# Hybrid layer with two gated FFNs around a convolution and recurrent mixer

A Trainium2 kernel in Tile, and a series of changes to it. Each change is traced through the code, then its result is given.

Each large product splits both operands into a high and a low `F32R` part, and a `Pair` object forms two weight tiles' worth of output from seven Winograd-style products over half blocks. A task list gives each step a load, a prep and a run part; loads and preps are issued ahead by `AHEAD_LOAD` and `AHEAD_PREP`, and every `mm3` ends in `tick()`, which paces the functions queued with `later`. Activation blocks live in 56 slots of `xp`, weights in `wp`, and product temporaries in tag `t` of each scope's pool (tag `halo` in the mixer scope). The mixer scope interleaves generators: chunk builds, triangular solves, scans, and the z and convolution units, which stage results through DRAM tiles. Tile derives semaphores from tile accesses, and order rests mainly on data dependences, on when each slot is given back and on the kernel's `keep_in_program_order` calls.

## The inputs

The reference program's inputs, by name, type and shape:

~~~text
x: float32 [1, 1024, 1024]
ffn1_norm: float32 [1, 1024]
ffn1_w_in: float32 [1, 1024, 5632]
ffn1_w_out: float32 [1, 2816, 1024]
mix_norm: float32 [1, 1024]
w_mix_in: float32 [1, 1024, 3592]
conv_short_w: float32 [1, 3, 512]
conv_out_norm: float32 [1, 512]
gdn_conv_w: float32 [1, 4, 1536]
gdn_A_log: float32 [1, 4]
gdn_dt_bias: float32 [1, 4]
gdn_out_norm: float32 [1, 128]
w_mix_out: float32 [1, 1024, 1024]
ffn2_norm: float32 [1, 1024]
ffn2_w_in: float32 [1, 1024, 5632]
ffn2_w_out: float32 [1, 2816, 1024]
final_norm: float32 [1024]
~~~

## The kernel

This version passes the check below. Parts that the changes do not touch are left out, as marked.

~~~python
from contextlib import ExitStack
import concourse.bass as bass
import concourse.tile as tile
from concourse import mybir
from concourse._compat import with_exitstack
F32 = mybir.dt.float32
F32R = mybir.dt.float32r
AF = mybir.ActivationFunctionType
ALU = mybir.AluOpType
P = 128
D = 1024
T = 1024
KT = D // P
KH = KT // 2
HALF = 512
NH = T // HALF
FF = 2816
NJ = FF // P
NK = NJ // 2
HEADS = 4
C = 128
NCH = T // C
CPH = NCH // NH
EPS = 1e-6
SLOTS = 56
RAWS = 8
WBUFS = 7
TEMPS = 16
AHEAD_PREP, AHEAD_LOAD = 4, 9
BLK = 32
NB = C // BLK
PACE = (2.7, 2.05)
EARLY = 5
C_ID, C_LE, C_GT, C_ONE = 0, 128, 256, 384
C_IND = 512
C_PN = C_IND + 2
C_PP = C_PN + 8
NCONST = C_PP + 8
V_N = {"ffn1": 0, "mix": 8, "ffn2": 16, "final": 24}
V_CS = 32
V_CO = V_CS + 12
V_GC = V_CO + 4
V_AL = V_GC + 48
V_DT = V_AL + 4
V_GN = V_DT + 4
NVEC = V_GN + 1
# ... lines 47 to 65 left out
):
    nc = tc.nc
    PS = bass.MemoryType.PSUM
    const = ctx.enter_context(tc.tile_pool(name="const", bufs=1))
    dram = ctx.enter_context(tc.tile_pool(name="dram", bufs=1, space=bass.MemoryType.DRAM))
    wp = ctx.enter_context(tc.tile_pool(name="wp", bufs=1))
    xp = ctx.enter_context(tc.tile_pool(name="xp", bufs=1))
    def slot(dt, name):
        return xp.tile([P, HALF], dt, name=name, tag="s", bufs=SLOTS)
    def raw_tile(name="raw"):
        return wp.tile([P, HALF], F32, name=name, tag="raw", bufs=RAWS)
    def tt_tile(name):
        return wp.tile([P, HALF], F32, name=name, tag="tt", bufs=4)
# ... lines 79 to 88 left out
    def wsplit(src):
        return split(src, lambda dt, name: wp.tile([P, HALF], dt, name=name, tag=name, bufs=WBUFS), ("whi", "wlo"))
    def pool_tt(out, in0, in1, op):
        tc.keep_in_program_order(nc.gpsimd.tensor_tensor(out=out, in0=in0, in1=in1, op=op))
    tasks, done_to = [], [0, 0, 0]
    def task(run=None, prep=None, load=None):
        tasks.append((load, prep, run))
    def run_tasks(to=None, between=None):
        to = len(tasks) if to is None else to
        while done_to[2] < to:
# ... lines 99 to 110 left out
    def psum(tag="ps"):
        bufs = {"ps": 8, "mm": 4, "aux": 4}[tag]
        return scope["ps"].tile([P, 512], F32, name=f"ps_{tag}", tag=tag, bufs=bufs)
    def temp4(dt, name):
        return scope["temp"](dt, name)
    def temp(dt, name):
        return temp4(dt, name)[:, 3:HALF + 3]
    vs = const.tile([P, NVEC], F32, name="vs")
    nc.scalar.dma_start(out=vs, in_=vec)
    cs = const.tile([P, NCONST], F32, name="cs")
    nc.scalar.dma_start(out=cs, in_=cst)
    early = const.tile([P, 1], F32, name="early")
# ... lines 123 to 131 left out
    def vcol(i):
        return vs[:, i:i + 1]
    def heads(ap):
        return ap.rearrange("p (h i) -> p h i", h=HEADS)
    def over_heads(ap):
        return ap.unsqueeze(1).broadcast_to([ap.shape[0], HEADS, ap.shape[1]])
    def along(ap, n=P):
        return ap.unsqueeze(2).broadcast_to([P, ap.shape[1], n])
    count, queue = [0], []
    def later(n, f):
        queue.append((count[0] + n, f))
    def tick():
# ... lines 144 to 148 left out
    def mm3(ps, whi, wlo, xhi, xlo, start, stop):
# ... lines 150 to 152 left out
        tick()
    def prod(ps, w, xs, start):
        for k in range(KH):
            ks = slice(k * P, (k + 1) * P)
            mm3(ps, w[0][:, ks], w[1][:, ks], xs[k][0], xs[k][1], start and k == 0, k == KH - 1)
    class Norm:
        def __init__(self, hh, bank="ps"):
            self.hh, self.acc, self.rb, self.bank, self.waiting = hh, None, None, bank, []
# ... lines 161 to 167 left out
        def factor(self, total):
            ms = const.tile([P, 4], F32, name="ms", tag="ms", bufs=2)
            nc.vector.tensor_scalar(out=ms, in0=total, scalar1=1.0 / D, scalar2=EPS, op0=ALU.mult, op1=ALU.add)
            self.rs = const.tile([P, 4], F32, name="rs", tag="rs", bufs=4)
            nc.gpsimd.tensor_tensor(out=self.rs, in0=ms, in1=pneg[:, 0:4], op=ALU.pow)
        def reduce(self):
            cp = psum(self.bank)
            for b in range(4):
# ... lines 176 to 179 left out
        def by_tokens(self, src):
            tot = const.tile([P, 8], F32, name="tot", tag="tot", bufs=2)
# ... lines 182 to 185 left out
            both = const.tile([P, 4], F32, name="both", tag="both", bufs=2)
# ... lines 187 to 196 left out
        def after(self, n, m):
            later(n, self.reduce)
            later(n + m, self.spread)
        def then(self, f):
            if self.rb is None:
                self.waiting.append(f)
            else:
                f()
# ... lines 205 to 209 left out
        def gain(self, d):
            return vcol(self.g + d)
# ... lines 212 to 215 left out
        def split1(self, d):
            self.b["A11" if d < KH else "A12"][d % KH] = split(self.h[0][d], slot)
# ... lines 218 to 223 left out
        def sums(self, part, rb):
            h, b = self.h, self.b
            if part == 0:
                for k in range(KH):
                    s1, s2 = h[1][k], h[0][k]
                    nc.vector.tensor_tensor(out=s1, in0=s1, in1=rb, op=ALU.mult)
                    nc.vector.tensor_tensor(out=s2, in0=s2, in1=s1, op=ALU.subtract)
                    b["S1"][k] = split(s1, slot)
                    b["nS2"][k] = split(s2, slot)
            if part == 1:
                for k in range(KH):
                    a22, s2 = h[1][k + KH], h[0][k]
                    nc.vector.scalar_tensor_tensor(out=a22, in0=a22, scalar=self.gain(k + KH), in1=rb,
                                                   op0=ALU.mult, op1=ALU.mult)
                    s4 = temp(F32, "s4")
                    self.s4.append(s4)
                    pool_tt(s4, h[0][k + KH], s2, ALU.add)
                    nc.vector.tensor_tensor(out=s2, in0=s2, in1=a22, op=ALU.add)
                    b["S3"][k] = split(s2, slot)
            if part == 2:
                for k in range(KH):
                    b["A22"][k] = split(h[1][k + KH], slot)
                for k in range(KH):
                    b["S4"][k] = split(self.s4[k], slot)
    class Pair:
        def __init__(self, x, srcs, first, done):
            self.x, self.srcs, self.first, self.done = x, srcs, first, done
            self.r, self.t, self.w, self.pinned = {}, {}, {}, False
        def get(self, *names):
            for n in names:
                row, col_ = int(n[1]) - 1, int(n[2]) - 1
                self.r[n] = load(self.srcs[col_][:, row * HALF:(row + 1) * HALF])
        def ready(self, n, src=None):
            self.w[n] = wsplit(self.r[n] if src is None else src)
        def tsum(self, n, p, q, op):
            self.t[n] = tt_tile(n)
            pool_tt(self.t[n], p, q, op)
            self.ready(n, self.t[n])
# ... lines 262 to 270 left out
        def run_p2(self):
            prod(self.x_ps, self.w.pop("B21"), self.x.b["A12"], False)
            self.done("C11", self.first(self.x_ps))
        def head1(self):
            return self.run_p1, lambda: self.ready("B11"), lambda: self.get("B11")
        def head2(self):
            return self.run_p2, lambda: self.ready("B21"), lambda: self.get("B21")
        def both(self, k):
            if k == 0:
                self.z, self.y = psum(), psum()
            ks = slice(k * P, (k + 1) * P)
            for ps, t, s in ((self.z, "T1", "S1"), (self.y, "T2", "nS2")):
                w = self.w[t]
                mm3(ps, w[0][:, ks], w[1][:, ks], *self.x.b[s][k], k == 0, k == KH - 1)
            if k == KH - 1:
                self.w.pop("T1"), self.w.pop("T2")
                self.u2 = temp4(F32, "u2")
                nc.vector.tensor_tensor(out=self.u2[:, 3:HALF + 3], in0=self.y, in1=self.p1[:, 3:HALF + 3], op=ALU.add)
        def body(self):
            r, t = self.r, self.t
            def inner(a):
                return a[:, 3:HALF + 3]
            def prep_p6():
                t["T1"] = tt_tile("T1")
                pool_tt(t["T1"], r["B12"], r["B11"], ALU.subtract)
                self.tsum("T2", t["T1"], r["B22"], ALU.subtract)
            def run_p6():
                self.y = psum()
                prod(self.y, self.w.pop("T2"), self.x.b["nS2"], True)
                self.u2 = temp4(F32, "u2")
                nc.vector.tensor_tensor(out=inner(self.u2), in0=self.y, in1=inner(self.p1), op=ALU.add)
            def run_p5():
                self.z = psum()
                prod(self.z, self.w.pop("T1"), self.x.b["S1"], True)
            def run_p7():
                prod(self.y, self.w.pop("T3"), self.x.b["S3"], False)
                c = temp4(F32, "c22")
                nc.vector.tensor_tensor(out=inner(c), in0=self.y, in1=inner(self.p1), op=ALU.add)
                nc.vector.tensor_tensor(out=inner(c), in0=self.z, in1=inner(c), op=ALU.add)
                self.done("C22", c)
            def run_p4():
                prod(self.y, self.w.pop("T4"), self.x.b["A22"], False)
                nc.vector.tensor_tensor(out=inner(self.p1), in0=self.y, in1=inner(self.p1), op=ALU.add)
                self.done("C21", self.p1)
            def run_p3():
                prod(self.z, self.w.pop("B22"), self.x.b["S4"], False)
                nc.vector.tensor_tensor(out=inner(self.u2), in0=self.z, in1=inner(self.u2), op=ALU.add)
                self.done("C12", self.u2)
            yield run_p6, prep_p6, lambda: self.get("B11", "B12", "B22")
            yield run_p5, lambda: self.ready("T1", t["T1"])
            yield run_p7, lambda: self.tsum("T3", r["B22"], r["B12"], ALU.subtract)
            yield run_p4, lambda: self.tsum("T4", r["B21"], t["T2"], ALU.add), lambda: self.get("B21")
            yield run_p3, lambda: self.ready("B22")
    def all_pairs(pairs, x, norm2, between={}):
        norm2.then(lambda: x.sums(0, norm2.rb))
        for a in (0, 2):
            products = list(zip(*(p.body() for p in pairs[a:a + 2])))
            if a == 0:
                for one, two in zip(*products[:2]):
                    task(None, one[1], one[2])
                    task(None, two[1])
                for k in range(KH):
                    task(lambda k=k: [p.both(k) for p in pairs[:2]])
            for n, two in enumerate(products):
                if a == 0 and n == 1:
                    task(lambda: norm2.then(lambda: x.sums(2, norm2.rb)),
                         lambda: norm2.then(lambda: x.sums(1, norm2.rb)))
                if a > 0 or n > 1:
                    for t in two:
                        task(*t)
            if a in between:
                task(between[a])
        for i in range(4, len(pairs)):
            body = list(pairs[i].body())
            if EARLY <= i + 1 < len(pairs):
                body[2:2] = [pairs[i + 1].head1()]
                body[4:4] = [pairs[i + 1].head2()]
            for t in body:
                task(*t)
    def gate_pair(x, w_in, j, gs, store):
        t = {}
        def first(ps):
            c = temp4(F32, "c11")
            nc.scalar.activation(out=c[:, 3:HALF + 3], in_=ps, func=AF.Silu)
            return c
        def done(n, tile_):
# ... lines 357 to 360 left out
            if other in t:
                hf = 0 if n in ("C11", "C12") else 1
                g = t["C12"] if hf == 0 else t["C22"]
                nc.vector.tensor_tensor(out=g, in0=g, in1=t["C21" if hf else "C11"], op=ALU.mult)
                gs[j, hf] = g
                store(j, hf)
        return Pair(x, (w_in[j, 0], w_in[j, 1]), first, done)
    G_BLOCKS = ("A11", "A12", "A22", "S1", "nS2", "S3", "S4")
    def ffn_in(x, norms, w_in, name, start=None):
        gs = {}
        g_dr = {n: [dram.tile([P, HALF], F32, name=f"{name}{n}{k}") for k in range(NK)] for n in G_BLOCKS}
        def put(n, k, g):
            nc.sync.dma_start(out=g_dr[n][k], in_=g)
        def store(j, hf):
            k = j // 2
            if hf == 0:
                put("A11" if j % 2 == 0 else "A12", k, gs[j, 0])
            elif j % 2:
                put("A22", k, gs[j, 1])
            if j % 2 and (j, 0) in gs and (j, 1) in gs:
                a11, a12, a21, a22 = gs[j - 1, 0], gs[j, 0], gs[j - 1, 1], gs[j, 1]
                s = {}
                def make(n, p, q, op):
                    s[n] = temp(F32, n)
                    pool_tt(s[n], p, q if q is not None else s[{"nS2": "S1", "S4": "nS2"}[n]],
                            op)
                    put(n, k, s[n])
                for i, args in enumerate((("S1", a21, a22, ALU.add), ("nS2", a11, None, ALU.subtract),
                                          ("S3", a11, a21, ALU.subtract), ("S4", a12, None, ALU.add))):
                    later(8 + 5 * i, lambda args=args: make(*args))
        pairs = [gate_pair(x, w_in, j, gs, store) for j in range(NJ)]
        if start is None:
            early_heads(pairs[:EARLY])
# ... lines 394 to 396 left out
        return g_dr
    def early_heads(pairs):
        for p in pairs:
            task(*p.head1())
        for p in pairs:
            task(*p.head2())
    def ffn_out(acc, fill, g_dr, w_out, t1_done, t2_done, by_tile=False):
        tsum = {}
        rows = {"B11": (0, 0), "B12": (0, 1), "B21": (1, 0), "B22": (1, 1)}
        def get(n, k):
            row, c = rows[n]
            return load(w_out[2 * k + row][:, c * HALF:(c + 1) * HALF])
        def step(banks, a, b, k, start, held=None):
# ... lines 410 to 418 left out
            def ready():
                if b == "B11":
                    tsums("T1", r["B12"], r["B11"], ALU.subtract)
                if b == "B22":
                    tsums("T3", r["B22"], r["B12"], ALU.subtract)
                if b == "nT2":
                    tsums("nT2", tsum["T1", k], r["B22"], ALU.subtract)
                if b == "T4":
                    t = tsum[b, k] = tsum.pop(("nT2", k))
                    pool_tt(t, t, r["B21"], ALU.add)
                ops["x"] = split(r["x"], temp, ("ghi", "glo"))
                ops["w"] = wsplit(tsum[b, k] if b[0] != "B" else r[b])
# ... lines 431 to 441 left out
            else:
                held.append(one)
                task(None, ready, loads)
        def product(banks, a, b, start, *to, then=None, after=None, by_tile=False):
            held = []
            for k in range(NK):
# ... lines 448 to 474 left out
    def scoped(stack, name, temps=0):
        scope["sb"] = stack.enter_context(tc.tile_pool(name=name, bufs=1))
        scope["ps"] = stack.enter_context(tc.tile_pool(name=name + "ps", bufs=1, space=PS))
        scope["temp"] = lambda dt, n: scope["sb"].tile([P, HALF + 4], dt, name=n, tag="t", bufs=temps)
# ... lines 479 to 485 left out
    h_dr = [[dram.tile([P, HALF], F32, name=f"h_dr{hf}{d}") for d in range(KT)] for hf in range(NH)]
    with ExitStack() as stack:
# ... lines 488 to 497 left out
        def get_x(hf, *ds):
            for d in ds:
                tc.keep_in_program_order(nc.sync.dma_start(out=h[hf][d], in_=xT[hf, d]))
        def first_heads(pairs):
            early = pairs[:EARLY]
            four = early[:4]
# ... lines 504 to 529 left out
            def then():
                for d in range(KH, KT):
                    first(d)
                norms[1].by_tokens(rows2)
# ... lines 534 to 551 left out
        def t1_done():
            for d in range(KT):
                nm[0].square(d)
                nc.sync.dma_start(out=h_dr[0][d], in_=acc[0][d])
            nm[0].after(14, 4)
            def go():
                for d in range(KT):
                    xm.norm1(nm[0].rb, d)
                    xm.split1(d)
            nm[0].then(go)
        def t2_done(d):
            nm[1].square(d, nc.vector if d < KH else None)
            nc.sync.dma_start(out=h_dr[1][d], in_=acc[1][d])
            if d < KH:
                xm.begin2(d)
        ffn_out(acc, fill, g_dr, w1_out, t1_done, t2_done)
        task(lambda: nm[1].after(8, 4))
        rb2 = const.tile([P, HALF], F32, name="rb2")
        nm[1].then(lambda: nc.scalar.copy(out=rb2, in_=nm[1].rb))
        wba = const.tile([P, 12, 8], F32, name="wba")
        nc.sync.dma_start(out=wba[:, 0:KT, :], in_=w_ba)
        nc.vector.tensor_tensor(out=wba[:, KT:12, :], in0=wba[:, KH:KT, :], in1=wba[:, 0:KH, :], op=ALU.subtract)
        wba2 = const.tile([P, 12, 16], F32R, name="wba2")
        nc.scalar.copy(out=wba2[:, :, 0:8], in_=wba)
        nc.vector.tensor_tensor(out=wba2[:, :, 8:16], in0=wba, in1=wba2[:, :, 0:8].bitcast(F32), op=ALU.subtract)
        ba = const.tile([P, NCH, 8], F32, name="ba")
        def project_ba(hf):
            pb = psum()
            parts = ([(0, "A11"), (KH, "A12")], [(0, "S1"), (KT, "A22")])[hf]
            steps = [(w0 + k, xm.b[n][k][i]) for w0, n in parts for k in range(KH) for i in range(2)]
            for n, (k, v) in enumerate(steps):
                nc.tensor.matmul(out=pb[0:16, :], lhsT=wba2[:, k, :], rhs=v, start=(n == 0), stop=(n == len(steps) - 1))
            bas = temp(F32, "bas")
            nc.scalar.copy(out=bas[0:16], in_=pb[0:16, :])
            later(10, lambda: finish_ba(hf, bas))
        def finish_ba(hf, bas):
            pt = psum()
# ... lines 589 to 592 left out
            bl = const.tile([P, CPH, 8], F32, name="bl", tag="bl", bufs=1)
            nc.vector.tensor_copy(out=bl, in_=ptv[:, :, 8:16])
            bah = ba[:, hf * CPH:(hf + 1) * CPH, :]
            nc.vector.tensor_tensor(out=bah, in0=ptv[:, :, 0:8], in1=bl, op=ALU.add)
            if hf == 1:
                gates()
        def small(name, n=NCH * HEADS):
            return const.tile([P, n], F32, name=name, tag=name)
        def ch(ap):
            return ap.rearrange("p (c e) -> p c e", e=HEADS)
        beta = small("beta")
        gcol = small("gcol")
        def gates():
            nc.scalar.activation(out=ch(beta), in_=ba[:, :, 0:4], func=AF.Exp, scale=-1.0)
            nc.vector.tensor_scalar(out=beta, in0=beta, scalar1=1.0, scalar2=None, op0=ALU.add)
            nc.vector.reciprocal(out=beta, in_=beta)
            ya = small("ya")
            nc.vector.tensor_tensor(out=ch(ya), in0=ba[:, :, 4:8],
                                    in1=vs[:, V_DT:V_DT + 4].unsqueeze(1).broadcast_to([P, NCH, HEADS]), op=ALU.add)
            ny = small("ny")
            nc.vector.tensor_scalar(out=ny, in0=ya, scalar1=-1.0, scalar2=None, op0=ALU.mult)
            nc.vector.tensor_tensor(out=ny, in0=ny, in1=ya, op=ALU.min)
            nc.scalar.activation(out=ny, in_=ny, func=AF.Exp)
            ealog = small("ealog", 4)
            nc.scalar.activation(out=ealog, in_=vs[:, V_AL:V_AL + 4], func=AF.Exp)
            ut = small("ut")
            nc.vector.tensor_scalar(out=ut, in0=ny, scalar1=2.0, scalar2=None, op0=ALU.add)
            nc.vector.reciprocal(out=ut, in_=ut)
            nc.vector.tensor_tensor(out=ut, in0=ut, in1=ny, op=ALU.mult)
            s2 = small("s2")
            nc.vector.tensor_tensor(out=s2, in0=ut, in1=ut, op=ALU.mult)
            poly = small("poly")
            nc.vector.tensor_scalar(out=poly, in0=s2, scalar1=1.0 / 15, scalar2=1.0 / 13, op0=ALU.mult, op1=ALU.add)
            for n in (11, 9, 7, 5, 3, 1):
                nc.vector.tensor_tensor(out=poly, in0=poly, in1=s2, op=ALU.mult)
                nc.vector.tensor_scalar(out=poly, in0=poly, scalar1=1.0 / n, scalar2=None, op0=ALU.add)
            nc.vector.tensor_tensor(out=poly, in0=poly, in1=ut, op=ALU.mult)
            nc.vector.tensor_scalar(out=ya, in0=ya, scalar1=0.0, scalar2=None, op0=ALU.max)
            nc.vector.scalar_tensor_tensor(out=gcol, in0=poly, scalar=2.0, in1=ya, op0=ALU.mult, op1=ALU.add)
            nc.vector.tensor_scalar(out=gcol, in0=gcol, scalar1=-1.0, scalar2=None, op0=ALU.mult)
            nc.vector.tensor_tensor(out=ch(gcol), in0=ch(gcol),
                                    in1=ealog.unsqueeze(1).broadcast_to([P, NCH, HEADS]), op=ALU.mult)
        qkv_dr = [[dram.tile([CPH, P, HEADS, C], F32, name=f"qkv_dr{g}{hf}") for hf in range(NH)] for g in range(3)]
        v_dr = [dram.tile([P, HALF + 3], F32, name=f"v_dr{n}") for n in range(HEADS)]
        u_dr = [dram.tile([P, HALF + 3], F32, name=f"u_dr{n}") for n in range(12)]
        def conv4(n, hf, u, acc):
            wc = V_GC + 4 * n
            nc.scalar.activation(out=acc, in_=u[:, 3:HALF + 3], func=AF.Copy, scale=vcol(wc + 3))
            for i in range(3):
                nc.vector.scalar_tensor_tensor(out=acc, in0=u[:, i:i + HALF], scalar=vcol(wc + i), in1=acc,
                                               op0=ALU.mult, op1=ALU.add)
            nc.scalar.activation(out=acc, in_=acc, func=AF.Silu)
            nc.sync.dma_start(out=qkv_dr[n // HEADS][hf][:, :, n % HEADS, :].rearrange("c p i -> p c i"),
                              in_=acc.rearrange("p (c i) -> p c i", c=CPH))
        def qkv_pair(n):
            us = {}
            def first(ps):
                u = temp4(F32, "u")
                nc.scalar.copy(out=u[:, 3:HALF + 3], in_=ps)
                return u
            def done(name, tile_):
                us[name] = tile_
                i = int(name[2]) - 1
                t1, t2 = (us.get(f"C{hf}{i + 1}") for hf in (1, 2))
                if t1 is not None and t2 is not None:
                    nc.scalar.copy(out=t2[:, 0:3], in_=t1[:, HALF:HALF + 3])
                    nc.sync.dma_start(out=u_dr[n + i], in_=t2[:, 0:HALF + 3])
                    nc.gpsimd.memset(t1[:, 0:3], 0.0)
                    if n < 2 * HEADS + 2:
                        conv4(n + i, 0, t1, temp(F32, "cv"))
                    else:
                        nc.sync.dma_start(out=v_dr[n + i - 2 * HEADS], in_=t1[:, 0:HALF + 3])
            return Pair(xm, (w_qkv[n], w_qkv[n + 1]), first, done)
        pairs = [qkv_pair(n) for n in (4, 6, 0, 2, 8, 10)]
        early_heads(pairs[:EARLY])
        all_pairs(pairs, xm, nm[1], {0: lambda: project_ba(0), 2: lambda: project_ba(1)})
        order = [w_z[t] for t in range(HEADS)] + [w_cv[i * 4 + t] for t in range(4) for i in (1, 2, 0)]
        loaded, ahead = [], []
        def load_unit():
            if order:
                src = order.pop(0)
                loaded.append([load(src[:, i * HALF:(i + 1) * HALF]) for i in range(2)])
        def get_unit():
            if loaded:
                ahead.append([wsplit(r) for r in loaded.pop(0)])
        n_qkv = len(tasks)
        task(None, get_unit, load_unit)
        task(None, None, load_unit)
        run_tasks(n_qkv)
    z_dr = [dram.tile([P, HEADS, HALF], F32, name=f"z_dr{hf}") for hf in range(NH)]
    y_dr = [[[dram.tile([P, 2, HALF], F32, name=f"y_dr{part}{hf}{pr}") for pr in range(2)]
             for hf in range(NH)] for part in range(2)]
    with ExitStack() as stack:
        scoped(stack, "mx")
        mx = scope["sb"]
        def halo(dt, name):
            return mx.tile([P, HALF + 4], dt, name=name, tag="halo", bufs=3)
        scope["temp"] = halo
        a21 = []
        for k in range(KH):
            r = tt_tile("h21")
            nc.sync.dma_start(out=r, in_=h_dr[1][k])
            nc.vector.scalar_tensor_tensor(out=r, in0=r, scalar=xm.gain(k), in1=rb2, op0=ALU.mult, op1=ALU.mult)
            a21.append(split(r, slot))
        xs_all = [xm.b["A11"] + xm.b["A12"], a21 + xm.b["A22"]]
        gd_tiles = [slot(F32, "gd") for _ in range(22)]
        ring, used = {"r0": [slot(F32R, "r0") for _ in range(2)]}, {}
# ... lines 700 to 704 left out
        def gt_tile(name, bufs=None):
            if name not in ring:
                return mx.tile([P, HEADS * P], F32, name=name, tag=name, bufs=bufs)
            used[name] = used.get(name, -1) + 1
            return ring[name][used[name] % len(ring[name])]
        def col(name, n=HEADS):
            return mx.tile([P, n], F32, name=name, tag=name, bufs=2)
# ... lines 712 to 714 left out
                nc.tensor.matmul(out=ps[:, sl], lhsT=lhs[:, sl], rhs=rhs[:, sl], start=start, stop=stop)
        def flip(src):
            ps = psum("aux")
            for t in range(HEADS):
                sl = slice(t * P, (t + 1) * P)
                nc.tensor.transpose(out=ps[:, sl], in_=src[:, sl], identity=ident)
            return ps
        def cols(a, c):
            return a[:, c * HEADS:(c + 1) * HEADS]
        ghi = mx.tile([P, NCH * HEADS], F32R, name="ghi")
        nc.vector.tensor_copy(out=ghi, in_=gcol)
        glo = mx.tile([P, NCH * HEADS], F32R, name="glo")
        nc.vector.tensor_tensor(out=glo, in0=gcol, in1=ghi.bitcast(F32), op=ALU.subtract)
        mask = mx.tile([P, 2 * P], F32R, name="mask")
        nc.vector.tensor_copy(out=mask[:, 0:P], in_=gt)
        nc.vector.tensor_copy(out=mask[:, P:2 * P], in_=ones)
        yfull, x64s = [], []
        for i in range(2):
            yf = mx.tile([P, HEADS * P], F32, name=f"yf{i}")
            nc.gpsimd.memset(yf, 0.0)
            yfull.append(yf)
            xs = mx.tile([64, HEADS * 64], F32, name=f"x64{i}")
            nc.gpsimd.memset(xs, 0.0)
            x64s.append(xs)
        def hd(ap):
            return ap.rearrange("p (h i) -> p h i", h=HEADS)
        def small_tile(name, bufs=2):
            return mx.tile([P, HEADS * BLK], F32, name=name, tag=name, bufs=bufs)
        def rows(r, n=BLK):
            return slice(r * BLK, r * BLK + n)
        def blocks(ps, pairs, lhs, rhs):
            for src, dst in pairs:
                for t in range(HEADS):
                    nc.tensor.matmul(out=ps[rows(dst), t * BLK:(t + 1) * BLK], lhsT=lhs(t, src, dst),
                                     rhs=rhs(t, src), start=True, stop=True,
                                     tile_position=(src * BLK, dst * BLK))
        def compact(a):
            return lambda t, r, *_: a[rows(r), t * BLK:(t + 1) * BLK]
        chunk = {}
        per_chunk = {n: small(n) for n in ("bk2", "gl", "qn", "qn2")}
        stash = [{n: dram.tile([P, HEADS * P], F32, name=f"st_{n}{c}") for n in ("kg", "qg", "v", "kd", "at", "lt")}
                 for c in range(NCH)]
        diag_l = [dram.tile([CPH, HEADS, P, BLK], F32, name=f"diag_l{g}") for g in range(NH)]
        diag_x = [dram.tile([CPH, HEADS, P, BLK], F32, name=f"diag_x{g}") for g in range(NH)]
        def keep(c, name, tile_):
            nc.sync.dma_start(out=stash[c][name], in_=tile_)
        def build(c):
# ... lines 762 to 765 left out
            r0 = []
            for part in (ghi, glo):
                r = gt_tile("r0")
                nc.gpsimd.tensor_tensor(out=heads(r), in0=over_heads(le), in1=along(cols(part, c).bitcast(F32)),
                                        op=ALU.mult)
                r0.append(r)
            yield
            yield
            ssq = col("ssq", 2 * HEADS)
            pk2 = flip(kT)
            for t in range(HEADS):
                junk = mx.tile([P, P], F32, name="junk", tag="junk", bufs=1)
# ... lines 778 to 820 left out
            for t in range(HEADS):
                junk = mx.tile([P, P], F32, name="junk", tag="junk", bufs=1)
# ... lines 823 to 841 left out
        def solve(g):
            nb = CPH * HEADS * NB
            hr = BLK // 2
            lb, xb = [tt_tile(f"lb{i}")[0:nb] for i in range(2)], [tt_tile(f"xb{i}")[0:nb] for i in range(2)]
            for i in range(2):
                half = slice(i * HALF, (i + 1) * HALF)
                nc.sync.dma_start(out=lb[i], in_=diag_l[g].rearrange("c h (r i) j -> (c h r) (i j)", i=BLK)[:, half])
                nc.sync.dma_start(out=xb[i], in_=eye[:, half])
            yield
            for j in range(BLK - 1):
                lrow, xrow = ((t[j // hr][:, j % hr * BLK:(j % hr + 1) * BLK]) for t in (lb, xb))
                for i in range(2):
                    lo, hi = max(j + 1, i * hr), (i + 1) * hr
                    if lo >= hi:
                        continue
                    n = hi - lo
                    tmp = mx.tile([nb, hr * hr], F32, name="sv", tag="sv", bufs=1)
                    tv = tmp[:, 0:n * (j + 1)].rearrange("p (a b) -> p a b", b=j + 1)
                    nc.vector.tensor_tensor(out=tv, in0=lrow[:, lo:hi].unsqueeze(2).broadcast_to([nb, n, j + 1]),
                                            in1=xrow[:, 0:j + 1].unsqueeze(1).broadcast_to([nb, n, j + 1]),
                                            op=ALU.mult)
                    xv = xb[i].rearrange("p (a b) -> p a b", b=BLK)[:, lo - i * hr:hi - i * hr, 0:j + 1]
                    nc.vector.tensor_tensor(out=xv, in0=xv, in1=tv, op=ALU.subtract)
                yield
            for i in range(2):
                half = slice(i * HALF, (i + 1) * HALF)
                nc.sync.dma_start(out=diag_x[g].rearrange("c h (r i) j -> (c h r) (i j)", i=BLK)[:, half], in_=xb[i])
            yield
        def finish(c):
# ... lines 871 to 907 left out
            p64 = mx.tile([P, HEADS * 64], F32, name="p64", tag="p64", bufs=1)
# ... lines 909 to 921 left out
        def scan(c):
# ... lines 923 to 949 left out
            for t in range(HEADS):
                sl = slice(t * P, (t + 1) * P)
                if state is not None:
                    nc.tensor.matmul(out=po[:, sl], lhsT=qg[:, sl], rhs=state[:, sl], start=True, stop=False)
                nc.tensor.matmul(out=po[:, sl], lhsT=at[:, sl], rhs=vn[:, sl], start=(state is None), stop=True)
            zt = gt_tile("zt", 1)
# ... lines 956 to 960 left out
            for t in range(HEADS):
                junk = mx.tile([P, P], F32, name="junk", tag="junk", bufs=1)
# ... lines 963 to 966 left out
            fac = col("fac")
            nc.gpsimd.tensor_tensor(out=fac, in0=oss, in1=pneg[:, 0:HEADS], op=ALU.pow)
            nc.vector.tensor_tensor(out=fac, in0=fac, in1=qn, op=ALU.mult)
            for t in range(HEADS):
                sl = slice(t * P, (t + 1) * P)
                nc.scalar.activation(out=ot[:, sl], in_=po[:, sl], func=AF.Copy, scale=fac[:, t:t + 1])
            yield
            yield
# ... lines 975 to 980 left out
        def conv_norm(acc, t, hf):
            sq = mx.tile([P, HALF], F32, name="sq", tag="cs", bufs=3)
            nc.scalar.activation(out=sq, in_=acc, func=AF.Square)
            def reduce():
                pc2 = psum("mm")
                for b in range(4):
                    nc.tensor.matmul(out=pc2[:, 2 * b:2 * b + 2], lhsT=sq[:, b * P:(b + 1) * P], rhs=ind2,
                                     start=True, stop=True)
                ms = mx.tile([P, 8], F32, name="cms", tag="cms", bufs=2)
                nc.vector.tensor_scalar(out=ms, in0=pc2[:, 0:8], scalar1=1.0 / 64, scalar2=EPS,
                                        op0=ALU.mult, op1=ALU.add)
                rs = mx.tile([P, 8], F32, name="crs", tag="crs", bufs=2)
                nc.gpsimd.tensor_tensor(out=rs, in0=ms, in1=pneg[:, 0:8], op=ALU.pow)
                later(8, lambda: scale(rs))
            def scale(rs):
                rw = mx.tile([P, HALF], F32, name="rw", tag="cs", bufs=3)
                nc.scalar.copy(out=rw.rearrange("p (e i) -> p e i", i=64), in_=along(rs, 64))
                rb = psum("mm")
                for b in range(4):
                    nc.tensor.transpose(out=rb[:, b * P:(b + 1) * P], in_=rw[:, b * P:(b + 1) * P], identity=ident)
                nc.vector.scalar_tensor_tensor(out=acc, in0=acc, scalar=vcol(V_CO + t), in1=rb,
                                               op0=ALU.mult, op1=ALU.mult)
                nc.sync.dma_start(out=y_dr[0][hf][t // 2][:, t % 2, :], in_=acc)
            later(7, reduce)
        z_done = []
        def unit_steps(evac):
            w = ahead.pop(0)
            load_unit()
            get_unit()
            for hf in range(NH):
                ps = psum("mm")
                for k in range(KT):
                    wk, ks = w[k // KH], slice(k % KH * P, (k % KH + 1) * P)
                    mm3(ps, wk[0][:, ks], wk[1][:, ks], *xs_all[hf][k], k == 0, k == KT - 1)
                    if k < KT - 1:
                        yield
                evac(hf, ps)
                yield
        def z_steps():
            for t in range(HEADS):
                def evac(hf, ps):
                    s = mx.tile([P, HALF], F32, name="s", tag="cs", bufs=3)
                    nc.scalar.activation(out=s, in_=ps, func=AF.Silu)
                    nc.sync.dma_start(out=z_dr[hf][:, t, :], in_=s)
                yield from unit_steps(evac)
            z_done.append(True)
        def conv_steps():
            for t in range(4):
                ccs, us, accs = [], [], []
                def evac_c(hf, ps):
                    cc = mx.tile([P, HALF], F32, name="cc", tag="cs", bufs=3)
                    nc.scalar.copy(out=cc, in_=ps)
                    ccs.append(cc)
                def evac_h(hf, ps):
                    u = halo(F32, "u")
                    if hf == 0:
                        nc.vector.memset(u[:, 0:2], 0.0)
                    else:
                        nc.vector.tensor_copy(out=u[:, 0:2], in_=us[0][:, HALF:HALF + 2])
                    nc.vector.tensor_tensor(out=u[:, 2:HALF + 2], in0=ps, in1=ccs[hf], op=ALU.mult)
                    us.append(u)
                    wc = V_CS + 3 * t
                    acc = mx.tile([P, HALF], F32, name="acc", tag="acc", bufs=3)
                    nc.scalar.activation(out=acc, in_=u[:, 2:HALF + 2], func=AF.Copy, scale=vcol(wc + 2))
                    for i in range(2):
                        nc.vector.scalar_tensor_tensor(out=acc, in0=u[:, i:i + HALF], scalar=vcol(wc + i), in1=acc,
                                                       op0=ALU.mult, op1=ALU.add)
                    accs.append(acc)
                def evac_b(hf, ps):
                    nc.vector.tensor_tensor(out=accs[hf], in0=ps, in1=accs[hf], op=ALU.mult)
                    conv_norm(accs[hf], t, hf)
# ... lines 1052 to 1056 left out
        def late_convs():
            first = [(n, 0, v_dr[n - 8]) for n in (10, 11)]
            for n, hf, src in first + [(n, 1, u_dr[n]) for n in (4, 5, 6, 7, 0, 1, 2, 3, 8, 9, 10, 11)]:
# ... lines 1060 to 1062 left out
                conv4(n, hf, u, mx.tile([P, HALF], F32, name="cv", tag="acc", bufs=3))
# ... lines 1064 to 1073 left out
        def pipeline(gens, lag):
            gens, live = list(gens), []
            while gens or live:
                if gens and (not live or live[-1][1] >= lag):
                    live.append([gens.pop(0), 0])
                for e in list(live):
                    if next(e[0], live) is live:
                        live.remove(e)
                    else:
                        e[1] += 1
                        yield
# ... lines 1085 to 1092 left out
        def drive(main, n_main, side, n_side):
            for _ in main:
                pump(n_main)
                for _ in range(n_side):
                    next(side, None)
# ... lines 1098 to 1101 left out
            solving = solve(1)
            for _ in solving:
                next(solving, None)
                yield
        rings(qT=3, kT=3, vT=3, v=2, dec=3, kd=2, lt=2, eb=2)
        for _ in range(4):
            next(late)
        builds = pipeline([build(c) for c in range(CPH)], 3)
        drive(builds, PACE[0], late, 1)
        for _ in late:
            pass
        side = solve(0)
        drive(pipeline([build(c) for c in (4, 5)], 3), PACE[0], side, 3)
        for _ in side:
            pass
        rings(qT=2, kT=1, vT=1, v=1, dec=1, kd=1, lt=1, eb=1, kg=2, qg=2, vs=2, kds=2, at=2, lts=1, zt=1, ot=1)
        side = second_half()
        scans = pipeline([inverse_and_scan(c) for c in range(NCH)], 5)
        while CPH - 1 not in scanned:
            next(scans)
# ... lines 1122 to 1124 left out
        h2_dr = [[dram.tile([P, HALF], F32, name=f"h2_dr{hf}{d}") for d in range(KT)] for hf in range(NH)]
        x2 = Blocks(h2, "ffn2")
        norms2 = [Norm(h2[0], "mm"), Norm(h2[1])]
        def mix_out(part, hf, last, also=None):
# ... lines 1129 to 1134 left out
            def ready(u):
                if u == 0:
                    ys[:] = [split(y, slot) for y in ys]
                w[u] = [wsplit(r) for r in w[u]]
                if not last:
                    for d in (2 * u, 2 * u + 1):
                        h2[hf][d] = slot(F32, "h2")
                        tc.keep_in_program_order(nc.scalar.dma_start(out=h2[hf][d], in_=h_dr[hf][d]))
            def run(u, dd):
# ... lines 1144 to 1150 left out
                if last:
                    norms2[hf].square(d, nc.vector if hf else None)
                    nc.sync.dma_start(out=h2_dr[hf][d], in_=hn)
                    if hf == 1 and d >= KH:
                        x2.begin2(d - KH)
            for u in range(4):
                task(lambda u=u: run(u, 0), lambda u=u: ready(u), lambda u=u: loads(u))
                task(lambda u=u: run(u, 1), also and (lambda u=u: also(u)))
        run_tasks()
        def between():
            for _ in range(2):
                next(scans, None)
# ... lines 1163 to 1180 left out
    with ExitStack() as stack:
# ... lines 1182 to 1184 left out
        def pre_scaled(d):
            return d % 3 == 1
# ... lines 1187 to 1212 left out
        ms, rs = (const.tile([P, 4], F32, name=n) for n in ("last_ms", "last_rs"))
# ... lines 1214 to 1230 left out
def _constants(np):
    a = np.arange(P)
    cols = [np.eye(P), a[:, None] <= a[None, :], a[:, None] > a[None, :], np.ones((P, P))]
    cols.append(a[:, None] // 64 == np.arange(2)[None, :])
    cols.append(np.full((P, 8), -0.5))
    cols.append(np.where(np.arange(8) < HEADS, 0.5, -0.5)[None, :] + np.zeros((P, 8)))
    return np.concatenate([np.asarray(c, np.float32) for c in cols], axis=1)
def kernel(**inputs):
    import numpy as np
    import concourse.bacc as _bacc
    import concourse.tile as _tile
    from concourse.bass_utils import run_bass_kernel_spmd as _run
    a = {k: np.asarray(v) for k, v in inputs.items()}
    def chan(v):
        return v.reshape(-1, P).T
    def w_in(w):
        w = w.reshape(KT, P, 2, NJ, P).transpose(3, 2, 1, 0, 4)
        return w.reshape(NJ, 2, P, KT * P)
    def col_tiles(w):
        n = w.shape[1] // P
        return w.reshape(KT, P, n, P).transpose(2, 1, 0, 3).reshape(n, P, KT * P)
# ... lines 1252 to 1267 left out
        "w_cv": col_tiles(wm[:, 0:1536]),
        "w_mo": a["w_mix_out"][0].reshape(2, 4, P, 4, 2 * P).transpose(0, 3, 2, 1, 4).reshape(2, 4, P, 1024),
        "w2_in": w_in(a["ffn2_w_in"][0]),
        "w2_out": a["ffn2_w_out"][0].reshape(NJ, P, D),
        "cst": _constants(np),
        "eye": np.broadcast_to(np.eye(BLK, dtype=np.float32).reshape(1, BLK * BLK), (64, BLK * BLK)),
        "vec": np.concatenate(vec, axis=1),
    }
    arrays = {k: np.ascontiguousarray(v) for k, v in arrays.items()}
    nc = _bacc.Bacc("TRN2", target_bir_lowering=False, num_devices=1)
    args = [nc.dram_tensor(k, v.shape, mybir.dt.from_np(v.dtype), kind="ExternalInput").ap()
            for k, v in arrays.items()]
    out = nc.dram_tensor("out_0_dram", (NH, KT, P, HALF), F32, kind="ExternalOutput").ap()
    with _tile.TileContext(nc) as tc:
        tile_hybrid(tc, *args, out)
    r = _run(nc, [arrays], core_ids=[0])
    got = r.results[0]["out_0_dram"]
    return np.ascontiguousarray(got.transpose(0, 3, 1, 2).reshape(1, T, D))
~~~

## The check

Each version is built for the chip and then run in the instruction-level simulator with its race detector on. The run must end, and the outputs must be finite and agree with the reference within bounds. A version can fail by a data race (a PSUM bank conflict among them), a semaphore race, a deadlock, NaN or inf, wrong values, a read of memory that it has not written, or a refusal by the build. The simulator fills memory that was never written with NaN and refuses most reads of bytes that still belong to an earlier tile. Tile gives a tile its slot at its first write; tiles of one tag take their slots in the order in which the code first writes them, while other ready work may be reordered; a deadlock over slots is found when the kernel is built.

## Change 1, to the kernel above

~~~diff
--- before.py
+++ after.py
@@ -1001,7 +1001,7 @@
                 nc.vector.scalar_tensor_tensor(out=acc, in0=acc, scalar=vcol(V_CO + t), in1=rb,
                                                op0=ALU.mult, op1=ALU.mult)
                 nc.sync.dma_start(out=y_dr[0][hf][t // 2][:, t % 2, :], in_=acc)
-            later(7, reduce)
+            later(10 if t < 3 else 7, reduce)
         z_done = []
         def unit_steps(evac):
             w = ahead.pop(0)
@@ -1108,6 +1108,14 @@
             next(late)
         builds = pipeline([build(c) for c in range(CPH)], 3)
         drive(builds, PACE[0], late, 1)
+        yfull, x64s = [], []
+        for i in range(2):
+            yf = mx.tile([P, HEADS * P], F32, name=f"yf{i}")
+            nc.gpsimd.memset(yf, 0.0)
+            yfull.append(yf)
+            xs = mx.tile([64, HEADS * 64], F32, name=f"x64{i}")
+            nc.gpsimd.memset(xs, 0.0)
+            x64s.append(xs)
         for _ in late:
             pass
         side = solve(0)
@@ -1274,7 +1282,7 @@
         "vec": np.concatenate(vec, axis=1),
     }
     arrays = {k: np.ascontiguousarray(v) for k, v in arrays.items()}
-    nc = _bacc.Bacc("TRN2", target_bir_lowering=False, num_devices=1)
+    nc = _bacc.Bacc("TRN2", target_bir_lowering=False, num_devices=1, dynamic_dma_scratch_size=1024)
     args = [nc.dram_tensor(k, v.shape, mybir.dt.from_np(v.dtype), kind="ExternalInput").ap()
             for k, v in arrays.items()]
     out = nc.dram_tensor("out_0_dram", (NH, KT, P, HALF), F32, kind="ExternalOutput").ap()
~~~

The change runs `reduce` in `conv_norm` ten ticks after the square when `t < 3`, allocates and zeroes `yfull` and `x64s` again after the builds, and sets `dynamic_dma_scratch_size=1024`. Two things are to be checked: whether the three `cs` slots serve `sq`, `rw` and `cc` in first-write order without a circular wait, and whether the second `yf{i}` and `x64{i}` tiles obtain their slots before `finish` uses them.

Each half of a unit makes `KT` = 8 calls of `mm3`, each ending in `tick()`. Let half 0 write its `sq` at tick 0 and half 1 at tick 8. `evac_h` indexes `ccs[hf]`, so the next `t` opens with its `cc` tiles, at 16 and 24, read at 32 and 40. For `t < 3`, `reduce` runs at 10 and 18, `scale` at 18 and 26. First writes on `cs` are `sq`, `sq`, `cc`, `rw`, `cc`, `rw`. The fourth takes the slot read by `reduce` at 10, the fifth the one read at 18, the sixth that of the first `rw`, transposed at 18. Each request waits only on reads placed ahead of it, so no circle forms. `t == 3` keeps its delays.

`mx` has `bufs=1`, and a tile without `tag=` has its name as tag, so the second `yf0` takes the first one's slot. Once the name is rebound nothing reaches the old tile, so its accesses all precede the new `memset`. `finish` looks `yfull` up when it runs, and `scans` is built below the rebinding; Tile orders the `memset` before its accesses.

Verdict: it passes the check.

Result: the version passed the check.

## Change 2, to the kernel above

~~~diff
--- before.py
+++ after.py
@@ -25,12 +25,13 @@
 SLOTS = 56
 RAWS = 8
 WBUFS = 7
-TEMPS = 16
+TEMPS = 20
 AHEAD_PREP, AHEAD_LOAD = 4, 9
 BLK = 32
 NB = C // BLK
 PACE = (2.7, 2.05)
 EARLY = 5
+INSIDE = 2
 C_ID, C_LE, C_GT, C_ONE = 0, 128, 256, 384
 C_IND = 512
 C_PN = C_IND + 2
@@ -321,9 +322,14 @@
             yield run_p7, lambda: self.tsum("T3", r["B22"], r["B12"], ALU.subtract)
             yield run_p4, lambda: self.tsum("T4", r["B21"], t["T2"], ALU.add), lambda: self.get("B21")
             yield run_p3, lambda: self.ready("B22")
-    def all_pairs(pairs, x, norm2, between={}):
+    def all_pairs(pairs, x, norm2, between={}, twos=(0, 2)):
+        inside = pairs[EARLY:EARLY + INSIDE]
+        def heads_of(some):
+            for p in some:
+                task(*p.head1())
+                task(*p.head2())
         norm2.then(lambda: x.sums(0, norm2.rb))
-        for a in (0, 2):
+        for a in twos:
             products = list(zip(*(p.body() for p in pairs[a:a + 2])))
             if a == 0:
                 for one, two in zip(*products[:2]):
@@ -331,6 +337,7 @@
                     task(None, two[1])
                 for k in range(KH):
                     task(lambda k=k: [p.both(k) for p in pairs[:2]])
+                heads_of(inside[:1])
             for n, two in enumerate(products):
                 if a == 0 and n == 1:
                     task(lambda: norm2.then(lambda: x.sums(2, norm2.rb)),
@@ -338,11 +345,13 @@
                 if a > 0 or n > 1:
                     for t in two:
                         task(*t)
+                if a == 0 and n == 2:
+                    heads_of(inside[1:])
             if a in between:
                 task(between[a])
-        for i in range(4, len(pairs)):
+        for i in range(twos[-1] + 2, len(pairs)):
             body = list(pairs[i].body())
-            if EARLY <= i + 1 < len(pairs):
+            if EARLY + INSIDE <= i + 1 < len(pairs):
                 body[2:2] = [pairs[i + 1].head1()]
                 body[4:4] = [pairs[i + 1].head2()]
             for t in body:
@@ -600,6 +609,10 @@
             return const.tile([P, n], F32, name=name, tag=name)
         def ch(ap):
             return ap.rearrange("p (c e) -> p c e", e=HEADS)
+        ghi, glo = (const.tile([P, NCH * HEADS], F32R, name=n) for n in ("ghi", "glo"))
+        mask = const.tile([P, 2 * P], F32R, name="mask")
+        nc.vector.tensor_copy(out=mask[:, 0:P], in_=gt)
+        nc.vector.tensor_copy(out=mask[:, P:2 * P], in_=ones)
         beta = small("beta")
         gcol = small("gcol")
         def gates():
@@ -632,6 +645,8 @@
             nc.vector.tensor_scalar(out=gcol, in0=gcol, scalar1=-1.0, scalar2=None, op0=ALU.mult)
             nc.vector.tensor_tensor(out=ch(gcol), in0=ch(gcol),
                                     in1=ealog.unsqueeze(1).broadcast_to([P, NCH, HEADS]), op=ALU.mult)
+            nc.vector.tensor_copy(out=ghi, in_=gcol)
+            nc.vector.tensor_tensor(out=glo, in0=gcol, in1=ghi.bitcast(F32), op=ALU.subtract)
         qkv_dr = [[dram.tile([CPH, P, HEADS, C], F32, name=f"qkv_dr{g}{hf}") for hf in range(NH)] for g in range(3)]
         v_dr = [dram.tile([P, HALF + 3], F32, name=f"v_dr{n}") for n in range(HEADS)]
         u_dr = [dram.tile([P, HALF + 3], F32, name=f"u_dr{n}") for n in range(12)]
@@ -665,7 +680,7 @@
             return Pair(xm, (w_qkv[n], w_qkv[n + 1]), first, done)
         pairs = [qkv_pair(n) for n in (4, 6, 0, 2, 8, 10)]
         early_heads(pairs[:EARLY])
-        all_pairs(pairs, xm, nm[1], {0: lambda: project_ba(0), 2: lambda: project_ba(1)})
+        all_pairs(pairs, xm, nm[1], {0: lambda: project_ba(0), 2: lambda: project_ba(1)}, (0, 2, 4))
         order = [w_z[t] for t in range(HEADS)] + [w_cv[i * 4 + t] for t in range(4) for i in (1, 2, 0)]
         loaded, ahead = [], []
         def load_unit():
@@ -721,21 +736,6 @@
             return ps
         def cols(a, c):
             return a[:, c * HEADS:(c + 1) * HEADS]
-        ghi = mx.tile([P, NCH * HEADS], F32R, name="ghi")
-        nc.vector.tensor_copy(out=ghi, in_=gcol)
-        glo = mx.tile([P, NCH * HEADS], F32R, name="glo")
-        nc.vector.tensor_tensor(out=glo, in0=gcol, in1=ghi.bitcast(F32), op=ALU.subtract)
-        mask = mx.tile([P, 2 * P], F32R, name="mask")
-        nc.vector.tensor_copy(out=mask[:, 0:P], in_=gt)
-        nc.vector.tensor_copy(out=mask[:, P:2 * P], in_=ones)
-        yfull, x64s = [], []
-        for i in range(2):
-            yf = mx.tile([P, HEADS * P], F32, name=f"yf{i}")
-            nc.gpsimd.memset(yf, 0.0)
-            yfull.append(yf)
-            xs = mx.tile([64, HEADS * 64], F32, name=f"x64{i}")
-            nc.gpsimd.memset(xs, 0.0)
-            x64s.append(xs)
         def hd(ap):
             return ap.rearrange("p (h i) -> p h i", h=HEADS)
         def small_tile(name, bufs=2):
@@ -991,7 +991,7 @@
                                         op0=ALU.mult, op1=ALU.add)
                 rs = mx.tile([P, 8], F32, name="crs", tag="crs", bufs=2)
                 nc.gpsimd.tensor_tensor(out=rs, in0=ms, in1=pneg[:, 0:8], op=ALU.pow)
-                later(8, lambda: scale(rs))
+                later(16 if t < 3 else 8, lambda: scale(rs))
             def scale(rs):
                 rw = mx.tile([P, HALF], F32, name="rw", tag="cs", bufs=3)
                 nc.scalar.copy(out=rw.rearrange("p (e i) -> p e i", i=64), in_=along(rs, 64))
@@ -1001,7 +1001,7 @@
                 nc.vector.scalar_tensor_tensor(out=acc, in0=acc, scalar=vcol(V_CO + t), in1=rb,
                                                op0=ALU.mult, op1=ALU.mult)
                 nc.sync.dma_start(out=y_dr[0][hf][t // 2][:, t % 2, :], in_=acc)
-            later(7, reduce)
+            later(10 if t < 3 else 7, reduce)
         z_done = []
         def unit_steps(evac):
             w = ahead.pop(0)
@@ -1108,6 +1108,14 @@
             next(late)
         builds = pipeline([build(c) for c in range(CPH)], 3)
         drive(builds, PACE[0], late, 1)
+        yfull, x64s = [], []
+        for i in range(2):
+            yf = mx.tile([P, HEADS * P], F32, name=f"yf{i}")
+            nc.gpsimd.memset(yf, 0.0)
+            yfull.append(yf)
+            xs = mx.tile([64, HEADS * 64], F32, name=f"x64{i}")
+            nc.gpsimd.memset(xs, 0.0)
+            x64s.append(xs)
         for _ in late:
             pass
         side = solve(0)
@@ -1274,7 +1282,7 @@
         "vec": np.concatenate(vec, axis=1),
     }
     arrays = {k: np.ascontiguousarray(v) for k, v in arrays.items()}
-    nc = _bacc.Bacc("TRN2", target_bir_lowering=False, num_devices=1)
+    nc = _bacc.Bacc("TRN2", target_bir_lowering=False, num_devices=1, dynamic_dma_scratch_size=1024)
     args = [nc.dram_tensor(k, v.shape, mybir.dt.from_np(v.dtype), kind="ExternalInput").ap()
             for k, v in arrays.items()]
     out = nc.dram_tensor("out_0_dram", (NH, KT, P, HALF), F32, kind="ExternalOutput").ap()
~~~

The change runs the heads of `inside` pairs earlier, pairs the last qkv bodies, raises `TEMPS`, moves `ghi`, `glo`, `mask` to `const`, zeroes `yfull` and `x64s` later, delays `conv_norm` steps and shrinks the DMA scratch. Two things are to be checked: whether each pair's heads and body run once, heads first, and whether the `cs` and `acc` slots outlast the longer delays without a circular wait.

`NJ` is 22 and `inside` is `pairs[5:7]`. The heads of pairs 0 to 4 come early, pair 5 in `heads_of(inside[:1])`, pair 6 in `heads_of(inside[1:])`, and the single loop inserts a head only for `7 <= i + 1`, covering 7 to 21. Bodies are 0 to 3 from `twos`, then 4 to 21. With six qkv pairs `inside` holds only pair 5; `twos` = (0, 2, 4) gives bodies 0 to 5 and `range(6, 6)` is empty. Each head and body runs once, heads first. When `sums(2)` frees the `s4`, tag `t` holds ten `p1` and `c11`, four `s4`, two `u2` and the two tiles of `pairs[5]`, 18 of 20.

With `sq` written at ticks 0 and 8, eight `mm3` per half, `reduce` runs at 10 and 18, the next `cc` come at 16 and 24, `scale` at 26 and 34, `evac_h` at 32 and 40. The second `cc` takes the slot read at 10, the first `rw` the one read at 18, the second `rw` that of the first, transposed at 26. On `acc`, half 0 ends at 26 and half 1 at 34, while new tiles start at 32 and 40: two are open at most, leaving the third slot for a `cv`, whose accesses all stand in `conv4`.

Verdict: it passes the check.

Result: the version passed the check.

## Change 3, on top of change 2

~~~diff
--- before.py
+++ after.py
@@ -613,6 +613,14 @@
         mask = const.tile([P, 2 * P], F32R, name="mask")
         nc.vector.tensor_copy(out=mask[:, 0:P], in_=gt)
         nc.vector.tensor_copy(out=mask[:, P:2 * P], in_=ones)
+        yfull, x64s = [], []
+        for i in range(2):
+            yf = const.tile([P, HEADS * P], F32, name=f"yf{i}")
+            nc.gpsimd.memset(yf, 0.0)
+            yfull.append(yf)
+            xs = const.tile([64, HEADS * 64], F32, name=f"x64{i}")
+            nc.gpsimd.memset(xs, 0.0)
+            x64s.append(xs)
         beta = small("beta")
         gcol = small("gcol")
         def gates():
@@ -1108,14 +1116,6 @@
             next(late)
         builds = pipeline([build(c) for c in range(CPH)], 3)
         drive(builds, PACE[0], late, 1)
-        yfull, x64s = [], []
-        for i in range(2):
-            yf = mx.tile([P, HEADS * P], F32, name=f"yf{i}")
-            nc.gpsimd.memset(yf, 0.0)
-            yfull.append(yf)
-            xs = mx.tile([64, HEADS * 64], F32, name=f"x64{i}")
-            nc.gpsimd.memset(xs, 0.0)
-            x64s.append(xs)
         for _ in late:
             pass
         side = solve(0)
~~~

The change allocates and zeroes `yfull` and `x64s` in the `const` pool beside `mask`, instead of in `mx` after the builds. Two things are to be checked: whether `const` with these tiles fits in SBUF beside `wp`, `xp` and each scope's pool at `TEMPS = 20`, and whether the parts of `yfull` and `x64s` that `finish` relies on as zero are still zero when read.

The moved tiles need 2 × 2 KiB for `yf{i}` and 2 × 1 KiB for `x64{i}`, 6 KiB per partition. `wp` holds 8 `raw`, 4 `tt`, 7 `whi` and 7 `wlo` tiles of 2 KiB, 52 KiB; `xp` holds 56, 112 KiB; tag `t` at `TEMPS = 20` holds 20 × 516 × 4 bytes, 40.3 KiB. The Trainium skill's SBUF page gives 224 KiB a partition; with 1024 bytes of DMA scratch, 18.7 KiB remain for `const`. Its printed tiles, led by `cs` (2.1 KiB), `rb2` (2 KiB) and `mask` (1 KiB), come to about 9 KiB, and about 15 KiB with the 6 added. In the mixer scope `mx` gives up the same 6 KiB.

Each moved tile has its own name as tag and one slot in `const`, which stays open for the whole kernel, so no other tile takes those bytes. In the version it starts from, both names are unbound until `drive(builds, PACE[0], late, 1)` is over, so every statement using them runs after that point. The earlier `memset` is thus followed by the same accesses in the same order, and `finish` starts from zeros.

Verdict: it passes the check.

Result: the version passed the check.

## Change 4, on top of change 2

~~~diff
--- before.py
+++ after.py
@@ -25,7 +25,7 @@
 SLOTS = 56
 RAWS = 8
 WBUFS = 7
-TEMPS = 20
+TEMPS = 16
 AHEAD_PREP, AHEAD_LOAD = 4, 9
 BLK = 32
 NB = C // BLK
~~~

The change lowers `TEMPS` from 20 to 16 and keeps the early heads of the `inside` pairs. Two things are to be checked: whether 16 slots of tag `t` cover the `p1`, `c11`, `u2` and `c22` tiles live around `heads_of(inside[1:])`, and whether the temporaries `make` and `conv4` take from that tag can get slots without waiting on work ordered behind them.

When `all_pairs` reaches its products in the first FFN, the five pairs of `pairs[:EARLY]` have run both heads and each keeps a `p1` and a `c11`: 10 tiles of tag `t`. `sums(1)` is the prep of a task three behind `both(KH - 1)`, and `AHEAD_PREP` is 4, so four `s4` follow: 14. `both` adds a `u2` for two pairs: 16. Then `heads_of(inside[:1])` writes the `p1` of `pairs[5]`, the seventeenth, before `heads_of(inside[1:])` is reached.

The `s4` are last read by `split(self.s4[k], slot)` in `sums(2)`, the task behind both heads. `p1` and `c11` of pairs 0 and 1 end in `run_p4` and `run_p3`, their `u2` in a `make` queued after those; both runs accumulate into `self.y` and `self.z` only after `run_p7` has read them into `c22`; that `c22` is a `t` tile first written after this `p1`. Pairs 2 to 4 wait for bodies whose `u2` comes later still. Every holder's end depends on the write that waits for it, the `s4` through the `keep_in_program_order` in `split`, so the circle closes at 16 slots. `make` follows `run_p3`, and `conv4` belongs to the later qkv pairs; neither is reached.

Verdict: it deadlocks.

Result: the version deadlocked.

~~~text
DeadlockException: Deadlock detected!
Tile p1_775 (needed by I-776, InstTensorCopy from kernel.py::269) is waiting for a slot of tag 't' of pool 'f1' (bufs=16); all of that tag's slots are held by c11_493, c11_525, c11_551, c11_622, c11_642, p1_448, p1_450, p1_452, p1_454, p1_475, s4_689, s4_697, s4_705, s4_713, u2_746, u2_754.
Tile raw_841 (needed by I-842, InstDMACopy from kernel.py::82) is waiting for a slot of tag 'raw' (without tag= or offset=, a tile's tag is its name) of pool 'wp' (bufs=8); all of that tag's slots are held by raw_460, raw_499, raw_646, raw_668, raw_797, raw_799, raw_837, raw_839.
Tile T1_947 (needed by I-948, InstTensorTensor from kernel.py::93) is waiting for a slot of tag 'tt' of pool 'wp' (bufs=4); all of that tag's slots are held by T1_922, T2_924, T4_843, T4_864.
[cut]
~~~

## Change 5, on top of change 3

~~~diff
--- before.py
+++ after.py
@@ -25,7 +25,7 @@
 SLOTS = 56
 RAWS = 8
 WBUFS = 7
-TEMPS = 20
+TEMPS = 16
 AHEAD_PREP, AHEAD_LOAD = 4, 9
 BLK = 32
 NB = C // BLK
~~~

The change lowers `TEMPS` from 20 to 16 while `yfull` and `x64s` stay in `const`. Two things are to be checked: whether the pools, with `yfull` and `x64s` resident in `const`, fit in SBUF in every scope, and whether each first write to a tile of tag `t` finds one of 16 slots whose release does not depend on that write, with the `inside` heads run early.

The diff alters one number: tag `t` falls by 4 slots of 516 × 4 bytes, about 8 KiB a partition, in each scope that uses `TEMPS`. `const`, with `yf{i}` and `x64{i}` at 6 KiB, keeps its size, as do `wp` and `xp`. No pool grows against the version it starts from, so the memory fits.

In the first FFN the tiles of tag `t` are first written in this order: `p1` and `c11` of pairs 0 to 4, ten; four `s4` from `sums(1)`, a prep issued `AHEAD_PREP` = 4 tasks early; two `u2` from `both(KH - 1)`. All 16 slots are taken when `heads_of(inside[:1])` writes the `p1` of `pairs[5]`. The `s4` are freed by `sums(2)`, queued behind these heads. Pairs 0 and 1 free their `p1` and `c11` in `run_p4` and `run_p3`, and their `u2` in a `make` queued after those; both runs must wait until `run_p7` has read `self.y` and `self.z` into `c22`, and `c22` gets its slot only after this `p1`. Pairs 2 to 4 need a later `u2` first. The write waits on tiles whose last accesses all depend on it, those of the `s4` through the `keep_in_program_order` in `split`: a circular wait, and a deadlock at build time.

Verdict: it deadlocks.

Result: the version deadlocked.

~~~text
DeadlockException: Deadlock detected!
Tile p1_783 (needed by I-784, InstTensorCopy from kernel.py::269) is waiting for a slot of tag 't' of pool 'f1' (bufs=16); all of that tag's slots are held by c11_501, c11_533, c11_559, c11_630, c11_650, p1_456, p1_458, p1_460, p1_462, p1_483, s4_697, s4_705, s4_713, s4_721, u2_754, u2_762.
Tile raw_849 (needed by I-850, InstDMACopy from kernel.py::82) is waiting for a slot of tag 'raw' (without tag= or offset=, a tile's tag is its name) of pool 'wp' (bufs=8); all of that tag's slots are held by raw_468, raw_507, raw_654, raw_676, raw_805, raw_807, raw_845, raw_847.
Tile T1_955 (needed by I-956, InstTensorTensor from kernel.py::93) is waiting for a slot of tag 'tt' of pool 'wp' (bufs=4); all of that tag's slots are held by T1_930, T2_932, T4_851, T4_872.
[cut]
~~~
